# A change to a kernel

A Trainium2 kernel in raw Bass. Each change is traced through the code before it is run; then its result is given, and at the end why.

## The inputs

From the reference program:

~~~python
D_MODEL = 2048
BATCH = 1
SEQ = 256
DEPTH = 1
PLE_DIM = 256
D_FF = 5632
EPS = 1e-6
MLA_HEADS = 8
QK_NOPE = 128
QK_ROPE = 64
QK_HEAD = QK_NOPE + QK_ROPE
V_HEAD = 128
Q_LORA = 512
KV_LORA = 256
ROPE_BASE = 10000.0
Q_BLOCK = 128
MLA_OUT = MLA_HEADS * V_HEAD
MLA_IN = Q_LORA + KV_LORA + QK_ROPE
RWKV_HEAD = 64
RWKV_HEADS = 16
RWKV_DIM = RWKV_HEADS * RWKV_HEAD
DECAY_LORA = 64
AAA_LORA = 64
GATE_LORA = 128
GN_EPS = 64e-5
RWKV_IN = 3 * RWKV_DIM + DECAY_LORA + AAA_LORA + GATE_LORA
D_MIX = MLA_OUT + RWKV_DIM
D_IN = MLA_IN + RWKV_IN
kernel_name = "hymba_mla_rwkv7_macaron_ple"
~~~

The reference program's inputs, by name, type and shape:

~~~text
x: float32 [1, 256, 2048]
p: float32 [1, 1, 256, 256]
norm_ffn1: float32 [1, 2048]
w1_gate: float32 [1, 2048, 5632]
w1_up: float32 [1, 2048, 5632]
w1_down: float32 [1, 5632, 2048]
norm_mix: float32 [1, 2048]
w_in: float32 [1, 2048, 4160]
q_a_norm: float32 [1, 512]
w_q_b: float32 [1, 512, 1536]
kv_a_norm: float32 [1, 256]
w_kv_b: float32 [1, 256, 2048]
q_norm: float32 [1, 192]
k_norm: float32 [1, 192]
mu_shift: float32 [1, 3328]
w0: float32 [1, 1024]
w_w2: float32 [1, 64, 1024]
a0: float32 [1, 1024]
w_a2: float32 [1, 64, 1024]
w_g2: float32 [1, 128, 1024]
k_k: float32 [1, 1024]
k_a: float32 [1, 1024]
r_k: float32 [1, 16, 64]
ln_x_w: float32 [1, 1024]
ln_x_b: float32 [1, 1024]
w_out: float32 [1, 2048, 2048]
norm_ffn2: float32 [1, 2048]
w2_gate: float32 [1, 2048, 5632]
w2_up: float32 [1, 2048, 5632]
w2_down: float32 [1, 5632, 2048]
norm_ple: float32 [1, 2048]
w_ple_gate: float32 [1, 2048, 2048]
w_ple_proj: float32 [1, 256, 2048]
~~~

## The kernel

This version passes the check below. Parts that the changes do not touch are left out, as marked.

~~~python
from collections import namedtuple
from contextlib import ExitStack
import numpy as np
import concourse.bass as bass
from concourse import mybir
F32 = mybir.dt.float32
F32R = mybir.dt.float32r
U32 = mybir.dt.uint32
ALU = mybir.AluOpType
ACT = mybir.ActivationFunctionType
X_AXIS = mybir.AxisListType.X
P = 128
SEQ, D, FF, PLE = 256, 2048, 5632, 256
TT = SEQ // P
KD = D // P
HEADS, NOPE, ROPE, VH = 8, 128, 64, 128
# ... lines 17 to 20 left out
RH, RN = 16, 64
# ... lines 22 to 26 left out
CHUNK = 64
NCHUNK = SEQ // CHUNK
COLS = 512
BLK = 2048
NFF = FF // COLS
FKT = COLS // P
RAW, WHI, WLO = 3, 3, 2
# ... lines 34 to 36 left out
WIN_CHUNKS = [(0, Q_LORA), (Q_LORA, KV_LORA + ROPE), (MLA_IN + 3 * RD, LORA)] + \
             [(MLA_IN + COLS * j, COLS) for j in (0, 2, 4, 1, 3, 5)]
NEARLY = 3
QB = WIN + 4 * NEARLY
KVB = QB + HEADS * QK // COLS
WIN2 = KVB + 2
# ... lines 43 to 48 stand in the diff
def win_block(ci):
    return WIN + 4 * ci if ci < NEARLY else WIN2 + 4 * (ci - NEARLY)
def block_width(n):
# ... lines 52 to 90 left out
def hybrid_layer(nc, table, w, out):
    where = constant_table()[1]
    ctx = ExitStack()
    with ctx:
# ... lines 95 to 110 left out
        whi = sb("whi", [P, WHI, BLK], F32R)
        wlo = sb("wlo", [P, WLO, BLK], F32R)
        x = sb("x_resid", [P, TT, D])
        xT_hi = sb("xT_hi", [P, KD, SEQ], F32R)
        xT_lo = sb("xT_lo", [P, KD, SEQ], F32R)
        HT = base[0]
        hT_hi = sb("hT_hi", [P, FKT, SEQ], F32R)
        hT_lo = sb("hT_lo", [P, FKT, SEQ], F32R)
# ... lines 119 to 173 left out
        vv = sb("vv", [P, TT, 256])
# ... lines 175 to 180 left out
        X = sb("X", [P, 8, CHUNK], at=HT)
# ... lines 182 to 185 left out
        AB = sb("AB", [P, 8, 2 * CHUNK])
        AK = sb("AK", [P, 8, 2 * CHUNK])
        Y = sb("Y", [P, 8, RN])
        W1T = sb("W1T", [P, 2, TT, P])
        U = sb("U", [P, TT, 256])
        S = sb("S", [P, 2, RN])
        SP = sb("SP", [P, 2, RN])
        oo = sb("oo", [P, TT, 256])
        tmp = sb("tmp", [P, TT, 256])
        og = sb("og", [P, TT, 256])
# ... lines 196 to 223 left out
        PS = ctx.enter_context(nc.psum_tensor("PS", [P, 8, COLS], F32))
        ident = const("ident")
# ... lines 226 to 232 left out
        hi_ready, lo_ready, block_used = map(sem, ("hi_ready", "lo_ready", "block_used"))
# ... lines 234 to 250 left out
        PT_ready, attended, ho_ready, head_hi, heads_out = map(sem, ("PT_ready", "attended", "ho_ready", "head_hi", "heads_out"))
# ... lines 252 to 255 left out
        norm_used, front_ready, v_handed, turned, AR_a, AR_v = map(
# ... lines 257 to 259 left out
        ab_done, ak_done, ab_ready, ak_ready = map(sem, ("ab_done", "ak_done", "ab_ready", "ak_ready"))
        xinit, inv_q, inv_qs, inv_x = map(sem, ("xinit", "inv_q", "inv_qs", "inv_x"))
        low_ready, up_ready = sem("low_ready"), sem("up_ready")
        y_done, y_ready, w1_done, w1_ready, w2_done, w2_ready = map(
            sem, ("y_done", "y_ready", "w1_done", "w1_ready", "w2_done", "w2_ready"))
        ws_done, u_ready, rs_done, rs_copied, ds_done, s_ready, ou_done, ou_read = map(
            sem, ("ws_done", "u_ready", "rs_done", "rs_copied", "ds_done", "s_ready", "ou_done", "ou_read"))
        o_ready, o_turned = sem("o_ready"), sem("o_turned")
        proj_evac, p_loaded, p_turned, p_hi, p_ready, gate_ready, y_added, stored, first_tile_done = map(
            sem, ("proj_evac", "p_loaded", "p_turned", "p_hi", "p_ready", "gate_ready", "y_added", "stored", "first_tile_done"))
        block = ctx.enter_context(nc.Block())
        def f32(t):
            return t.bitcast(F32)
        READ_FFN1, READ_OUT, READ_FFN2 = 2, 2 + 4 * NFF, 6 + 4 * NFF
        def load_block(sp, n, src, it=0):
            kt, c = src.shape[1], src.shape[2]
            if n >= RAW:
                sp.wait_ge(lo_ready, n - RAW + 1 + 12 * it)
            sp.dma_start(raw[:, n % RAW, 0:kt * c].rearrange("p (k c) -> p k c", k=kt), src).then_inc(
                raw_loaded[n % RAW], 16)
        def split_hi(act, n, it=0):
            if n >= BLOCKS:
                return
            wd = block_width(n)
            act.wait_ge(raw_loaded[n % RAW], 16 * (n // RAW + 1) + 64 * it)
            if n >= WHI:
                act.wait_ge(block_used, n - WHI + 1 + 12 * it)
            nc.scalar.activation(whi[:, n % WHI, 0:wd], raw[:, n % RAW, 0:wd], ACT.Copy).then_inc(hi_ready, 1)
        def split_lo(dve, n, it=0):
            if n >= BLOCKS:
                return
            wd = block_width(n)
            dve.wait_ge(hi_ready, n + 1 + 12 * it)
            if n >= WLO:
                dve.wait_ge(block_used, n - WLO + 1 + 12 * it)
            nc.vector.tensor_tensor(wlo[:, n % WLO, 0:wd], raw[:, n % RAW, 0:wd], f32(whi[:, n % WHI, 0:wd]),
                                    ALU.subtract).then_inc(lo_ready, 1)
        def products(pe, n, hi, lo, kts, banks, cols, first, last, it=0):
            pe.wait_ge(lo_ready, n + 1 + 12 * it)
            wd = cols * len(banks)
            for j, kt in enumerate(kts):
                for t in range(TT):
                    for g in range(len(banks)):
                        acc = PS[:, banks[g][t], 0:cols]
                        c = slice(j * wd + g * cols, j * wd + (g + 1) * cols)
                        st, en = first and j == 0, last and j == len(kts) - 1
                        a, b = hi[:, kt, t * P:(t + 1) * P], lo[:, kt, t * P:(t + 1) * P]
                        nc.tensor.matmul(acc, a, whi[:, n % WHI, c], start=st, stop=False)
                        nc.tensor.matmul(acc, a, wlo[:, n % WLO, c], start=False, stop=False)
                        ins = nc.tensor.matmul(acc, b, whi[:, n % WHI, c], start=False, stop=en)
            ins.then_inc(block_used, 1)
# ... lines 311 to 325 left out
        def xT_parts_hi(act, k, units):
            for u in units:
                act.wait_ge(xT_turned, 8 * k + u + 1)
                for j in range(2):
                    kt = 2 * u + j
                    ins = nc.scalar.activation(xT_hi[:, kt, :], PS[:, turn_bank(k, u), j * SEQ:(j + 1) * SEQ], ACT.Copy,
                                               scale=gains[:, 16 * k + kt:16 * k + kt + 1])
                ins.then_inc(xT_hi_ready, 1)
        def xT_parts_lo(dve, k, units):
            for u in units:
                dve.wait_ge(xT_hi_ready, 8 * k + u + 1)
                for j in range(2):
                    kt = 2 * u + j
# ... lines 339 to 347 left out
        def h_turn(pe, f, i, it=0, b=6):
# ... lines 349 to 356 left out
        def down(pe, f, n, i, it=0, last=False, turn_next=False):
# ... lines 358 to 368 left out
        def first_products(pe):
            for j in range(FKT):
                pe.wait_ge(first_lo_ready if j < FKT // 2 else lo_ready, 1)
# ... lines 372 to 377 left out
            ins.then_inc(block_used, 1)
        def pe_columns(pe, f, n, i, it=0, turn_next=False):
# ... lines 380 to 386 left out
        def pe_ffn(pe, f, B):
# ... lines 388 to 396 left out
            if f == 0:
# ... lines 398 to 400 left out
                nc.tensor.transpose(PS[:, 7, 0:70], gain_rows[:, :], ident[0:70, 0:70]).then_inc(gains_turned, 1)
# ... lines 402 to 407 left out
        def silu(act, f, B, it=0):
            act.wait_ge(block_used, B + 4 + 12 * it)
# ... lines 410 to 412 left out
        def hT_part_hi(act, f, i, it=0, dst=None, b=6):
            act.wait_ge(h_turned, NFF * f + i + 1 + it)
            nc.scalar.activation((dst or hT_hi)[:, :, :].rearrange("p (b j) s -> p b (j s)", b=2), PS[:, b:b + 2, :],
                                 ACT.Copy).then_inc(hT_hi_ready, 1)
        def act_start(act):
            nc.scalar.activation(gate_step[:, 2:3], gains[:, 0:1], ACT.Copy).then_inc(table_loaded, 1)
            xT_parts_hi(act, 0, (0, 1))
            act.wait_ge(raw_loaded[0], 16)
            for c, done in ((slice(0, BLK // 2), first_hi_ready), (slice(BLK // 2, BLK), hi_ready)):
                nc.scalar.activation(whi[:, 0, c], raw[:, 0, c], ACT.Copy).then_inc(done, 1)
# ... lines 423 to 457 left out
        def hidden(dve, f, n, i, it=0):
            dve.wait_ge(silu_ready, NFF * f + i + 1 + it)
            dve.wait_ge(block_used, n + 12 * it)
# ... lines 461 to 464 left out
        def hT_part_lo(dve, f, i, it=0, dst=None, hi=None, b=6):
            dve.wait_ge(hT_hi_ready, NFF * f + i + 1 + it)
# ... lines 467 to 475 stand in the diff
            ins.then_inc(banks_read, 1)
        def dve_start(dve):
            xT_parts_lo(dve, 0, (0, 1))
            for c, begun, done in ((slice(0, BLK // 2), first_hi_ready, first_lo_ready), (slice(BLK // 2, BLK), hi_ready, lo_ready)):
                dve.wait_ge(begun, 1)
                nc.vector.tensor_tensor(wlo[:, 0, c], raw[:, 0, c], f32(whi[:, 0, c]), ALU.subtract).then_inc(done, 1)
# ... lines 482 to 484 left out
        def dve_columns(dve, f, n, i, it=0):
# ... lines 486 to 529 left out
        CHUNK_BANKS = [(4, 5), (6, 7)]
# ... lines 531 to 612 left out
        def z_out(act, ci):
            act.wait_ge(block_used, win_block(ci) + 4)
            cols = WIN_CHUNKS[ci][1]
# ... lines 616 to 622 left out
        def act_w_in(act):
            xT_parts_hi(act, 1, (4, 5))
            def lat_hi_parts(kts):
                for kt in kts:
                    dst = hT_hi[:, kt, :] if kt < 4 else kvT_hi[:, kt - 4, :]
                    ins = nc.scalar.activation(dst, PS[:, kt // 2, (kt % 2) * SEQ:(kt % 2 + 1) * SEQ], ACT.Copy,
                                               scale=gains[:, 64 + kt:65 + kt])
# ... lines 630 to 655 left out
            for j in range(3):
                act.wait_ge(block_used, QB + j + 1)
# ... lines 658 to 662 left out
            for half in range(2):
                act.wait_ge(block_used, KVB + half + 1)
                for g in range(2):
                    for t in range(TT):
                        c = (2 * half + g) * COLS
                        ins = nc.scalar.activation(kv[:, t, c:c + COLS], PS[:, 4 * half + 2 * g + t, :], ACT.Copy,
                                                   scale=rstd[:, 10 + t:11 + t])
# ... lines 670 to 718 left out
        def factor(dve, col, n, per_dim):
# ... lines 720 to 732 left out
        def dve_w_in(dve, front, with_decay):
            xT_parts_lo(dve, 1, (4, 5))
            def lat_lo_parts(kts):
                dve.wait_ge(lat_hi, 1 + kts[0] // 4)
                for kt in kts:
                    hi, lo = (hT_hi, hT_lo) if kt < 4 else (kvT_hi, kvT_lo)
# ... lines 739 to 882 left out
        def act_exps(act, it):
            for i, sc in enumerate((sc0, sc1)):
                act.wait_ge(neg_max, 2 * it + i + 1)
                for hh in range(4):
                    ins = nc.scalar.activation(sc[:, hh, :], sc[:, hh, :], ACT.Exp, bias=mx[:, i, hh:hh + 1],
                                               scale=ssq[:, 0, i, 4 * it + hh:4 * it + hh + 1], accum_out=den[:, i, hh:hh + 1])
# ... lines 889 to 919 left out
        def dve_q(dve):
            dve.wait_ge(q_squares, 2 * HEADS)
            nc.vector.tensor_scalar(ssq[:, 0, :, :], ssq[:, 0, :, :], 1.0 / QK, EPS, ALU.mult, ALU.add).then_inc(qk_var, 1)
# ... lines 923 to 940 left out
        GROUPS = RH // 4
# ... lines 942 to 960 left out
        def pool_aux(pool):
# ... lines 962 to 984 left out
            pool.wait_ge(block_used, QB + 3)
# ... lines 986 to 1004 left out
        def pool_rwkv(pool):
# ... lines 1006 to 1013 left out
            def finish(r):
                pool.wait_ge(out_centred, r + 1)
                if r:
                    pool.wait_ge(heads_out, 2 + r)
                g.tensor_tensor(og[:, :, :], oo[:, :, :], bc_t(lnc[:, 0, :]), ALU.mult).then_inc(norm_used, 1)
# ... lines 1019 to 1027 left out
                g.tensor_tensor(og[:, :, :], og[:, :, :], out_gate(r), ALU.mult).then_inc(o_ready, 1)
# ... lines 1029 to 1043 left out
        def gate_loads(engine, r):
            gc, wl3 = GC[r % 2], WL[r % 2]
            cols = bass.ds(256 * r, 256)
            for k, (m, b) in enumerate((("w_w2", "w0"), ("w_a2", "a0"))):
                engine.dma_start(wl3[0:64, k, :], w[m][:, cols]).then_inc(loaded(r)[0], 16)
                engine.dma_start(wl3[64:65, k, :], w[b][cols].unsqueeze(0)).then_inc(loaded(r)[0], 16)
            engine.dma_start(wl3[:, 2, :], w["w_g2"][:, cols]).then_inc(loaded(r)[0], 16)
            for k, name in enumerate(("k_k", "k_a", "r_k")):
                v = w[name] if name != "r_k" else w[name].rearrange("h n -> (h n)")
                engine.dma_start(gc[:, k, :], v[cols].unsqueeze(0).broadcast_to([P, 256])).then_inc(loaded(r)[0], 16)
        def norm_loads(sp, r):
            for k, name in enumerate(("ln_x_w", "ln_x_b")):
                sp.dma_start(lnc[:, k, :], w[name][bass.ds(256 * r, 256)].unsqueeze(0).broadcast_to([P, 256])).then_inc(norm_loaded, 16)
        def sp_rwkv(sp):
            sp.wait_ge(block_used, WOUT)
            sp.wait_ge(z_stored, 48)
            z_loads(sp, 1)
            gate_loads(sp, 1)
            sp.wait_ge(attended, 2)
            norm_loads(sp, 0)
            for r in range(1, GROUPS):
                if r < GROUPS - 1:
                    sp.wait_ge(z_stored, 96)
                    sp.wait_ge(v_handed, r)
                    sp.wait_ge(bonus_ready, r)
                    sp.wait_ge(front_ready, 4 * r)
                    z_loads(sp, r + 1)
                    gate_loads(sp, r + 1)
                sp.wait_ge(norm_used, r)
                norm_loads(sp, r)
            sp.wait_ge(lora_out, 5 * GROUPS)
            sp.wait_ge(bonus_ready, GROUPS)
        LOADS = 16 * (3 + 5 + 3)
        INV = LEVELS[1:]
# ... lines 1078 to 1090 left out
        def pe_gates(pe, r, part):
# ... lines 1092 to 1100 left out
            for t in range(TT):
# ... lines 1102 to 1108 left out
                elif part == 3:
# ... lines 1110 to 1113 left out
                elif part == 4:
                    pe.wait_ge(exps_ready, 5 * r + 3)
                    ins = nc.tensor.matmul(two, lora_t[:, 2, t * P:(t + 1) * P], wl3[:, 2, :], start=True, stop=True)
# ... lines 1117 to 1123 stand in the diff
                pe.wait_ge(AR_a, 3 * r + 1)
            if k == 3 and r:
                pe.wait_ge(rs_copied, 3 * r)
            for pr in range(2):
                for t in range(TT):
                    ins = nc.tensor.transpose(PS[:, TURN_BANKS[k], (2 * pr + t) * P:(2 * pr + t + 1) * P],
                                              (alpha, R_, B_, Kd)[k][:, t, pr * P:(pr + 1) * P], ident)
            ins.then_inc(turned, 1)
        def half(k):
            return slice(k * CHUNK, (k + 1) * CHUNK)
        def head(t, pr, par):
            return 4 * t + 2 * pr + par, slice((2 * pr + par) * RN, (2 * pr + par + 1) * RN)
        def score_products(bank, left):
            for t in range(TT):
                for pr in range(2):
                    for c in range(2):
                        for par in range(2):
                            tokens = slice(t * P + c * CHUNK, t * P + (c + 1) * CHUNK)
# ... lines 1142 to 1153 left out
        def by_chunks(bank, s, out_col, a, a_cols, b, start=True, stop=True):
            for c in range(2):
                ins = nc.tensor.matmul(PS[half(c), bank, out_col:out_col + CHUNK], a[half(c), s, a_cols], b[half(c)],
                                       start=start, stop=stop)
            return ins
        def pe_inverse(pe, r, levels):
            for n in levels:
                last = n == len(INV) - 1
                for h in range(2):
                    pe.wait_ge(low_ready, 9 * r + (1 if n == 0 else 2 * n + h))
                    for s, *_ in systems(4 * h, 4 * h + 4):
                        ins = by_chunks(HALF_BANKS[h][0], s, (s % 4) * CHUNK, AB, half(0), XT[:, s, :])
# ... lines 1166 to 1168 left out
                for h in range(2):
                    pe.wait_ge(inv_qs, 10 * r + 2 * n + h + 1)
                    pe.wait_ge(up_ready, 11 * r + (1 if n == 0 else 2 * n + h))
                    for s, *_ in systems(4 * h, 4 * h + 4):
# ... lines 1173 to 1185 stand in the diff
            pe.wait_ge(v_handed, r + 1)
            for s, t, pr, par in systems():
                sy, cc = head(t, pr, par)
                ins = by_chunks(0, sy, t * 256 + cc.start, AK, half(0), vv[:, t, cc])
            ins.then_inc(y_done, 1)
        def act_y(act, r):
# ... lines 1192 to 1202 stand in the diff
                    for c in range(2):
                        for par in range(2):
                            sy, cc = head(t, pr, par)
                            ins = nc.tensor.matmul(PS[half(par), 4 + c, (2 * pr + t) * CHUNK:(2 * pr + t + 1) * CHUNK],
                                                   alpha[half(c), t, cc], X[half(c), sy, :], start=True, stop=True)
            ins.then_inc(w1_done, 1)
            if nxt is not None:
                pe.wait_ge(exps_ready, 5 * nxt + 5)
# ... lines 1211 to 1216 stand in the diff
                    for pr, par, out_cols, cc in pairs:
# ... lines 1218 to 1233 stand in the diff
                        pe.wait_ge(w2_ready, 2 * r + 1)
                    for pr, par, out_cols, cc in pairs:
# ... lines 1236 to 1248 stand in the diff
                    turn(pe, nxt, 0)
# ... lines 1250 to 1270 stand in the diff
            pe_inverse(pe, 0, EARLY)
            for it in range(GROUPS):
                nxt = it + 1 if it < GROUPS - 1 else None
                pe_inverse(pe, it, LATER)
                if it:
                    pe_out(pe, it - 1)
# ... lines 1277 to 1287 stand in the diff
            act.wait_ge(lora_out, GATE_PARTS * r + part + 1)
            one, two = PS[:, gate_bank(r, 0), :], PS[:, gate_bank(r, 1), :]
            if part == 0:
                for src, dst in ((one, fr(r).sigw), (two, fr(r).aa)):
                    nc.scalar.activation(dst[:, :, :], tiles(src), ACT.Tanh, scale=0.5).then_inc(gates_ready, 1)
            elif part == 1:
                nc.scalar.activation(fr(r).pinv[:, :, :], tiles(one), ACT.Exp, bias=const("half_from_inv"), scale=-1.0).then_inc(exps_ready, 1)
# ... lines 1295 to 1300 left out
            else:
                if r >= 3:
                    act.wait_ge(o_ready, r - 2)
                nc.scalar.activation(out_gate(r), tiles(two), ACT.Copy).then_inc(exps_ready, 1)
        def act_alpha(act, r):
            act.wait_ge(turned, 4 * r + 1)
            nc.scalar.activation(ART[:, :, :, 0, :], PS[:, 3, :].rearrange("p (a t c) -> p a t c", a=2, t=TT), ACT.Copy).then_inc(AR_a, 1)
        def act_scores(act, r, before):
            act.wait_ge(turned, 4 * r + 3)
            nc.scalar.activation(BT[:, :, :], PS[:, 3, :].rearrange("p (a c) -> p a c", a=2), ACT.Copy).then_inc(AR_a, 1)
            act.wait_ge(turned, 4 * r + 4)
            nc.scalar.activation(KT[:, :, :], PS[:, 2, :].rearrange("p (a c) -> p a c", a=2), ACT.Copy).then_inc(AR_a, 1)
# ... lines 1313 to 1318 stand in the diff
                act_gates(act, r + 1, part)
        def act_square_key(act, r):
            act.wait_ge(kk_scaled, r + 1)
            nc.scalar.activation(tmp[:, :, :], fr(r).kk[:, :, :], ACT.Square).then_inc(kk_squared, 1)
        def act_square_out(act, r):
            act.wait_ge(out_centred, r + 1)
            nc.scalar.activation(tmp[:, :, :], oo[:, :, :], ACT.Square).then_inc(out_squared, 1)
        def act_inverse(act, r, levels):
            for n in levels:
                l = INV[n]
                for h in range(2):
                    act.wait_ge(inv_q, 10 * r + 2 * n + h + 1)
                    nc.scalar.activation(even_cols(Q[:, 4 * h:4 * h + 4, :], l),
                                         even_cols(PS[:, HALF_BANKS[h][0], 0:256].rearrange("p (s c) -> p s c", s=4), l),
                                         ACT.Copy).then_inc(inv_qs, 1)
                if n == 3 and 0 < r < GROUPS - 1:
# ... lines 1335 to 1338 left out
                    act_square_key(act, 1)
                if n == 0 and r:
# ... lines 1341 to 1360 stand in the diff
                    act.wait_ge(s_ready, 3 * r + c)
                    for pr in range(2):
                        ins = nc.scalar.activation(SP[:, pr, :], S[:, pr, :], ACT.Copy, scale=pc[:, r % 2, pr, c:c + 1])
                    ins.then_inc(decayed, 1)
# ... lines 1365 to 1381 stand in the diff
            z_out(act, NCH - 1)
            act_heads_hi(act)
            act_inverse(act, 0, EARLY)
            for it in range(GROUPS):
                nxt = it + 1 if it < GROUPS - 1 else None
                act_inverse(act, it, LATER)
                act_state(act, it, nxt)
                if nxt is not None:
# ... lines 1390 to 1395 stand in the diff
            def chain(ins):
                link(dve, ins)
# ... lines 1398 to 1439 left out
            def with_decay(r, k):
                aa, sigw, pin, pinv, pex, kk, bb, k2, tmn = fr(r)
                o, a, b = ((alpha, pex, kk[:, :, :]), (R_, pin, ZZ[r % 2][:, :, 0, :]), (B_, pinv, bb[:, :, :]), (Kd, pinv, k2[:, :, :]))[k]
                v.tensor_tensor(o[:, :, :], a[:, :, :], b, ALU.mult).then_inc(front_ready, 1)
# ... lines 1444 to 1449 left out
            def scores(r):
# ... lines 1451 to 1460 left out
                v.copy_predicated(odd_cols(X[:, :, :], 1), joins(1, 0, 8), odd_cols(AB[:, :, 0:CHUNK], 1)).then_inc(up_ready, 1)
                dve.wait_ge(up_ready, 11 * r + 1)
                flip(XT, X, 0, 8).then_inc(low_ready, 1)
# ... lines 1464 to 1466 left out
            def inverse(r, levels, nxt, before, heads=False):
                for n in levels:
                    l, last = INV[n], n == len(INV) - 1
                    for h in range(2):
# ... lines 1471 to 1474 left out
                        if last:
                            v.copy_predicated(odd_cols(X[:, mine, :], l), joins(l, 0, 4), odd_cols(src, l)).then_inc(up_ready, 1)
                        else:
                            v.copy_predicated(even_cols(XT[:, mine, :], l), joins(l, 1, 4), even_cols(src, l)).then_inc(low_ready, 1)
                            dve.wait_ge(low_ready, 9 * r + 2 * n + h + 2)
                            flip(X, XT, 4 * h, 4 * h + 4).then_inc(up_ready, 1)
                        if r and (n, h) == (2, 1):
                            front(r, "bonus")
                        if nxt is not None and h == 1:
                            for step in {2: ("key", "key share"), 3: ("key sum", "own key"), 4: ("unit key",)}[n]:
# ... lines 1485 to 1490 stand in the diff
                        if before is not None and (n, h) == (0, 1):
                            out_spread(before)
                            front(r, "read")
                        if before is not None and (n, h) == (1, 1):
                            front(r, "read gain")
                            front(r, "read sum")
            def state(r, nxt):
                dve.wait_ge(w2_ready, 2 * r + 2)
                for c in range(NCHUNK):
                    rows = slice((c % 2) * CHUNK, (c % 2 + 1) * CHUNK)
                    if c:
                        u = U[rows, c // 2, :].rearrange("p (pr par n) -> p par pr n", pr=2, par=2)
                        dve.wait_ge(ws_done, 3 * r + c)
                        v.tensor_tensor(u, u, PS[rows, 4:6, 0:P].rearrange("p b (pr n) -> p b pr n", pr=2),
                                        ALU.subtract).then_inc(u_ready, 1)
                    if nxt is not None and c:
                        with_decay(nxt, c - 1 if c < NCHUNK - 1 else NCHUNK - 1)
                    if c < NCHUNK - 1:
                        dve.wait_ge(ds_done, 3 * r + c + 1)
                        if c == 0:
                            v.tensor_tensor(S[:, :, :], PS[:, 0, 0:P].rearrange("p (pr n) -> p pr n", pr=2),
                                            pc[:, r % 2, :, 0:1].broadcast_to([P, 2, RN]), ALU.mult).then_inc(s_ready, 1)
                        else:
                            dve.wait_ge(decayed, 2 * r + c)
                            for pr in range(2):
                                ins = v.scalar_tensor_tensor(S[:, pr, :], PS[:, 0, pr * RN:(pr + 1) * RN], pc[:, r % 2, pr, c:c + 1],
                                                             SP[:, pr, :], ALU.mult, ALU.add)
                            ins.then_inc(s_ready, 1)
# ... lines 1519 to 1533 stand in the diff
                o_ = oo[:, :, :]
                chain(v.reduce_sum(hsg[:, 0, :], by_head(o_), axis=X_AXIS))
                chain(v.tensor_scalar(hsg[:, 0, :], hsg[:, 0, :], 1.0 / RN, None, ALU.mult))
                v.tensor_tensor(by_head(o_), by_head(o_), per_head(hsg[:, 0, :]), ALU.subtract).then_inc(out_centred, 1)
            def out_spread(r):
                if r == GROUPS - 1:
                    dve.wait_ge(out_centred, r + 1)
                    tt(tmp[:, :, :], oo[:, :, :], oo[:, :, :], ALU.mult)
# ... lines 1542 to 1544 left out
                v.tensor_scalar(hsg[:, 1, :], hsg[:, 1, :], 1.0 / RN, GN_EPS, ALU.mult, ALU.add).then_inc(out_var, 1)
            def out_last(r):
                dve.wait_ge(norm_used, r + 1)
                dve.wait_ge(out_pow, r + 1)
                tt(by_head(og[:, :, :]), by_head(og[:, :, :]), per_head(hsg[:, 1, :]), ALU.mult)
                tt(og[:, :, :], og[:, :, :], bonus[:, r % 2, :, :], ALU.add)
                dve.wait_ge(exps_ready, 5 * r + 5)
# ... lines 1552 to 1558 stand in the diff
            chain(v.memset(Q[:, :, :], 0.0))
            reads_out(0)
            scores(0)
            inverse(0, EARLY, None, None, True)
            for it in range(GROUPS):
                nxt = it + 1 if it < GROUPS - 1 else None
                inverse(it, LATER, nxt, None)
                state(it, nxt)
                if nxt is not None:
# ... lines 1568 to 1570 left out
                if nxt is not None:
                    scores(nxt)
                    out_centre(it)
# ... lines 1574 to 1581 stand in the diff
            return w[name].rearrange("(k p) n -> p k n", p=P)[:, k0:k1, c:c + n]
        def last_products(pe):
            n = GATE + 15
            pe.wait_ge(lo_ready, n + 1)
            for t in range(TT):
                for j in range(4):
                    acc, c = PS[:, CHUNK_BANKS[1][t], :], slice(j * COLS, (j + 1) * COLS)
                    a, b = xT_hi[:, 12 + j, t * P:(t + 1) * P], xT_lo[:, 12 + j, t * P:(t + 1) * P]
# ... lines 1590 to 1592 left out
                ins.then_inc((first_tile_done, block_used)[t], 1)
        @block.sync
        def _(sp):
            sp.dma_start(ident, table[:, 0:P]).then_inc(ident_loaded, 16)
# ... lines 1597 to 1619 left out
            def w_in_loads(chunks):
                for ci in chunks:
                    c, n = WIN_CHUNKS[ci]
                    for s in range(4):
                        load_block(sp, win_block(ci) + s, cols_of("w_in", c, n, 4 * s, 4 * s + 4))
            w_in_loads(range(NEARLY))
            for j in range(3):
                load_block(sp, QB + j, cols_of("w_q_b", j * COLS, COLS, 0, 4))
# ... lines 1628 to 1638 stand in the diff
            for j in range(4):
                for s in range(4):
                    load_block(sp, GATE + 4 * j + s, cols_of("w_ple_gate", j * COLS, COLS, 4 * s, 4 * s + 4))
# ... lines 1642 to 1645 left out
            for k, (t, c) in enumerate(LAST_PIECES):
# ... lines 1647 to 1650 left out
        def _(pool):
# ... lines 1652 to 1658 left out
            pool.wait_ge(heads_out, 2 + GROUPS)
# ... lines 1660 to 1664 left out
        def _(pe):
            pe.wait_ge(ident_loaded, 16)
            pe.wait_ge(gain_loaded, 16)
            nc.tensor.transpose(PS[:, 7, 0:16], gain_rows[0:16, :], ident[0:16, 0:16]).then_inc(gains_turned, 1)
            pe_ffn(pe, 0, FFN1)
# ... lines 1670 to 1676 stand in the diff
                if n == 14:
                    pe.wait_ge(banks_read, READ_OUT + 3)
                    turn_x(pe, 2, range(2))
                if n == 8:
                    pe.wait_ge(p_loaded, 16)
                    for kt in range(2):
                        for t in range(TT):
                            ins = nc.tensor.transpose(PS[:, 0, kt * SEQ + t * P:kt * SEQ + (t + 1) * P], p_in[:, t, kt * P:(kt + 1) * P], ident)
                    ins.then_inc(p_turned, 1)
            pe.wait_ge(p_ready, 1)
# ... lines 1687 to 1692 left out
            for j in range(4):
                if j >= 2:
                    pe.wait_ge(gate_ready, j - 1)
                for s in range(4):
# ... lines 1697 to 1704 left out
                    else:
                        products(pe, GATE + 4 * j + s, xT_hi, xT_lo, range(4 * s, 4 * s + 4), [CHUNK_BANKS[j % 2]], COLS, s == 0, s == 3)
                    if j == 0 and s < 2:
                        turn_x(pe, 3, (2 * s + 4, 2 * s + 5))
        @block.scalar
        def _(act):
            act.wait_ge(banks_read, 1)
# ... lines 1712 to 1718 stand in the diff
                    nc.scalar.activation(hT_hi[:, 0:2, :], PS[:, 0, :].rearrange("p (k s) -> p k s", k=2), ACT.Copy).then_inc(p_hi, 1)
            act.wait_ge(block_used, WOUT + 16)
            xT_parts_hi(act, 2, range(2))
            for half in range(2):
                split_hi(act, PROJ + half + 2)
                act.wait_ge(block_used, PROJ + half + 1)
# ... lines 1725 to 1730 left out
            def gate_out(j):
                act.wait_ge(block_used, GATE + 4 * j + 4)
                if j >= 2:
                    act.wait_ge(y_added, j - 1)
                for t in range(TT):
                    ins = nc.scalar.activation(gate_s[:, j % 2, t, :], PS[:, CHUNK_BANKS[j % 2][t], :], ACT.Sigmoid,
                                               scale=rstd[:, 6 + t:7 + t])
# ... lines 1738 to 1749 left out
            for t, c in LAST_PIECES:
                act.wait_ge((first_tile_done, block_used)[t], (1, GATE + 16)[t])
                nc.scalar.activation(gate_s[:, 1, t, c.start - D + COLS:c.stop - D + COLS],
                                     PS[:, CHUNK_BANKS[1][t], c.start - D + COLS:c.stop - D + COLS],
                                     ACT.Sigmoid, scale=rstd[:, 6 + t:7 + t]).then_inc(gate_ready, 1)
        @block.vector
        def _(dve):
            dve.wait_ge(gains_turned, 1)
            nc.vector.tensor_copy(gains[:, 0:16], PS[:, 7, 0:16]).then_inc(banks_read, 1)
# ... lines 1759 to 1773 stand in the diff
            dve_ffn(dve, 1, FFN2)
            def add_y(j):
                dve.wait_ge(gate_ready, j + 1)
                c = slice(j * COLS, (j + 1) * COLS)
                link(dve, nc.vector.tensor_tensor(gate_s[:, j % 2, :, :], gate_s[:, j % 2, :, :], proj[:, :, c], ALU.mult))
                nc.vector.tensor_tensor(x[:, :, c], x[:, :, c], gate_s[:, j % 2, :, :], ALU.add).then_inc(y_added, 1)
            for s in range(16):
                split_lo(dve, GATE + s + 1)
# ... lines 1782 to 1788 left out
            for k, (t, c) in enumerate(LAST_PIECES):
# ... lines 1790 to 1792 left out
                nc.vector.tensor_tensor(x[:, t, c], x[:, t, c], g, ALU.add).then_inc(y_added, 1)
# ... lines 1794 to 1813 left out
~~~

## The check

Each version is built for the chip and then run in the instruction-level simulator with its race detector on. The run must end, and the outputs must be finite and agree with the reference within bounds. A version can fail by a data race, a semaphore race, a deadlock, NaN or inf, wrong values, a read of memory that it has not written, or a refusal by the build. The simulator fills memory that was never written with NaN and refuses most reads of bytes that still belong to an earlier tile.

## Change 1, to the kernel above

~~~diff
--- before.py
+++ after.py
@@ -43,6 +43,7 @@
 LATE = 4 * (len(WIN_CHUNKS) - NEARLY)
 WOUT = WIN2 + LATE
 PROJ = WOUT + 16
+OUT_ORDER = [(0, 0), (0, 1), (1, 0), (1, 1), (0, 2), (0, 3), (1, 2), (1, 3)] + [(j, s) for j in (2, 3) for s in range(4)]
 FFN2 = PROJ + 2
 GATE = FFN2 + FFN_BLOCKS
 BLOCKS = GATE + 16
@@ -467,9 +468,9 @@
             nc.vector.tensor_tensor((dst or hT_lo)[:, :, :].rearrange("p (b j) s -> p b (j s)", b=2), PS[:, b:b + 2, :],
                                     f32((hi or hT_hi)[:, :, :]).rearrange("p (b j) s -> p b (j s)", b=2),
                                     ALU.subtract).then_inc(hT_ready, 1)
-        def update_x(dve, n, j, factor, it=0):
+        def update_x(dve, n, j, factor, it=0, b=None):
             dve.wait_ge(block_used, n + 1 + 12 * it)
-            b = 4 + 2 * (j % 2)
+            b = 4 + 2 * (j % 2) if b is None else b
             for t in range(TT):
                 ins = nc.vector.scalar_tensor_tensor(x[:, t, j * COLS:(j + 1) * COLS], PS[:, b + t, :], factor,
                                                      x[:, t, j * COLS:(j + 1) * COLS], ALU.mult, ALU.add)
@@ -1117,7 +1118,13 @@
             ins.then_inc(lora_out, 1)
         def systems(lo=0, hi=8):
             return [(s, s // 4, (s // 2) % 2, s % 2) for s in range(lo, hi)]
-        TURN_BANKS, READ_BANKS = (3, 0, 3, 2), (1, 2)
+        TURN_BANKS = (3, 0, 3, 2)
+        def read_banks(r):
+            return (1, 7) if r == GROUPS - 1 else (1, 2)
+        def inner(r, t):
+            return (6, 256 * t) if r == GROUPS - 1 else (6 + t, 0)
+        def out_bank(r):
+            return 1 if r >= GROUPS - 2 else 3
         def turn(pe, r, k):
             pe.wait_ge(front_ready, 4 * r + k + 1)
             if k == 2:
@@ -1173,13 +1180,15 @@
                         a, b = (Q, X) if last else (X, Q)
                         ins = by_chunks(HALF_BANKS[h][1], s, (s % 4) * CHUNK, a, half(0), b[:, s, :])
                     ins.then_inc(inv_x, 1)
+                if r == GROUPS - 1 and n in STEPS_LEVELS:
+                    w_out_steps(pe, *STEPS_LEVELS[n])
                 if n == len(INV) - 2:
                     pe_y(pe, r)
-        def own_tokens(pe, t):
+        def own_tokens(pe, r, t):
             for pr in range(2):
                 for par in range(2):
                     sy, cc = head(t, pr, par)
-                    ins = by_chunks(6 + t, sy, cc.start, AB, half(1), U[:, t, cc], start=False, stop=(pr, par) == (1, 1))
+                    ins = by_chunks(inner(r, t)[0], sy, inner(r, t)[1] + cc.start, AB, half(1), U[:, t, cc], start=False, stop=(pr, par) == (1, 1) and (t == 1 or r < GROUPS - 1))
             ins.then_inc(ou_done, 1)
         def pe_y(pe, r):
             pe.wait_ge(ak_ready, 2 * r + 2)
@@ -1192,11 +1201,13 @@
             act.wait_ge(y_done, r + 1)
             nc.scalar.activation(Y[:, :, :].rearrange("p s c -> p (s c)"), PS[:, 0, :], ACT.Copy).then_inc(y_ready, 1)
         def pe_state(pe, r, nxt):
+            if nxt is None:
+                w_out_steps(pe, *STEPS_Y)
             pe.wait_ge(y_ready, r + 1)
             for t in range(TT):
                 pe.wait_ge(up_ready, 11 * r + 10 + t)
                 for s, _, pr, par in systems(4 * t, 4 * t + 4):
-                    ins = by_chunks(6 + t, s, head(t, pr, par)[1].start, X, half(0), Y[:, s, :])
+                    ins = by_chunks(inner(r, t)[0], s, inner(r, t)[1] + head(t, pr, par)[1].start, X, half(0), Y[:, s, :])
                 ins.then_inc(w2_done, 1)
             for t in range(TT):
                 for pr in range(2):
@@ -1211,6 +1222,8 @@
             for c in range(NCHUNK):
                 t, rows = c // 2, half(c % 2)
                 pairs = [(pr, par, slice(pr * RN, (pr + 1) * RN), head(t, pr, par)[1]) for pr in range(2) for par in range(2)]
+                if nxt is None and c in STEPS_S:
+                    w_out_steps(pe, *STEPS_S[c])
                 if c:
                     pe.wait_ge(w1_ready, r + 1)
                     pe.wait_ge(s_ready, 3 * r + c)
@@ -1218,16 +1231,20 @@
                         ins = nc.tensor.matmul(PS[rows, 4 + par, out_cols], W1T[half(par), pr, t, rows], S[half(par), pr, :],
                                                start=True, stop=True)
                     ins.then_inc(ws_done, 1)
+                if c == 1 and nxt is None:
+                    pe.wait_ge(heads_out, 2 + r)
                 if c == 2:
                     pe.wait_ge(rs_copied, 3 * r + 1)
                 for pr, par, _, cc in pairs if c else ():
-                    ins = nc.tensor.matmul(PS[rows, READ_BANKS[par], (2 * t + pr) * RN:(2 * t + pr + 1) * RN],
+                    ins = nc.tensor.matmul(PS[rows, read_banks(r)[par], (2 * t + pr) * RN:(2 * t + pr + 1) * RN],
                                            ART[half(par), pr, t, 1, rows], S[half(par), pr, :], start=True, stop=True)
                 if c % 2:
                     ins.then_inc(rs_done, 1)
                 if c < NCHUNK - 1:
                     for pr, par, out_cols, cc in pairs:
                         nc.tensor.matmul(PS[half(par), 0, out_cols], Kd[rows, t, cc], vv[rows, t, cc], start=pr == 0, stop=False)
+                    if nxt is None and c in STEPS_U:
+                        w_out_steps(pe, *STEPS_U[c])
                     if c:
                         pe.wait_ge(u_ready, 3 * r + c)
                     else:
@@ -1236,13 +1253,14 @@
                         ins = nc.tensor.matmul(PS[half(par), 0, out_cols], B_[rows, t, cc], U[rows, t, cc], start=False, stop=pr == 1)
                     ins.then_inc(ds_done, 1)
                 if c < 2:
-                    pe.wait_ge(w2_ready, 2 * r + c + 1)
+                    pe.wait_ge(w2_ready, 2 * r + (2 if nxt is None else c + 1))
                     for pr in range(2):
                         for par in range(2):
                             sy, cc = head(c, pr, par)
-                            by_chunks(6 + c, sy, cc.start, AK, half(1), vv[:, c, cc], start=(pr, par) == (0, 0), stop=False)
+                            by_chunks(inner(r, c)[0], sy, inner(r, c)[1] + cc.start, AK, half(1), vv[:, c, cc],
+                                      start=(pr, par) == (0, 0) and inner(r, c)[1] == 0, stop=False)
                 if c == 2:
-                    own_tokens(pe, 0)
+                    own_tokens(pe, r, 0)
                 if nxt is not None and c == 2:
                     if r:
                         pe.wait_ge(heads_out, 2 + r)
@@ -1250,21 +1268,46 @@
             if nxt is not None:
                 turn(pe, nxt, 1)
                 turn(pe, nxt, 2)
+            if nxt is None:
+                w_out_steps(pe, *STEPS_OWN)
             pe.wait_ge(u_ready, 3 * r + 3)
-            own_tokens(pe, 1)
+            own_tokens(pe, r, 1)
             if nxt is not None:
                 turn(pe, nxt, 3)
         def pe_out(pe, r):
             pe.wait_ge(o_ready, r + 1)
             if r + 2 < GROUPS:
                 pe.wait_ge(exps_ready, 5 * r + 15)
+            elif r + 2 == GROUPS:
+                pe.wait_ge(ak_ready, 2 * GROUPS)
+            else:
+                pe.wait_ge(heads_out, 1 + GROUPS)
             for pr in range(2):
                 for t in range(TT):
-                    ins = nc.tensor.transpose(PS[:, 3, (2 * pr + t) * P:(2 * pr + t + 1) * P], og[:, t, pr * P:(pr + 1) * P], ident)
+                    ins = nc.tensor.transpose(PS[:, out_bank(r), (2 * pr + t) * P:(2 * pr + t + 1) * P], og[:, t, pr * P:(pr + 1) * P], ident)
             ins.then_inc(o_turned, 1)
+        OUT_BANKS = [(2, 3), (6, 7), (4, 5), (6, 7)]
         def w_out_block(pe, n):
-            j, s = n // 4, n % 4
-            products(pe, WOUT + n, xT_hi, xT_lo, range(4 * s, 4 * s + 4), [CHUNK_BANKS[j % 2]], COLS, s == 0, s == 3)
+            j, s = OUT_ORDER[n]
+            products(pe, WOUT + n, xT_hi, xT_lo, range(4 * s, 4 * s + 4), [OUT_BANKS[j]], COLS, s == 0, s == 3)
+        def w_out_steps(pe, lo, hi):
+            for k in range(lo, hi):
+                n, m = k // 24, k % 24
+                j, s = OUT_ORDER[n]
+                if m == 0:
+                    pe.wait_ge(hi_ready, WOUT + n + 1)
+                if m == 16:
+                    pe.wait_ge(lo_ready, WOUT + n + 1)
+                i, t = (m // 4, (m // 2) % 2) if m < 16 else ((m - 16) // 2, m % 2)
+                kt, c = 4 * s + i, slice(i * COLS, (i + 1) * COLS)
+                a = (xT_lo if m < 16 and m % 2 else xT_hi)[:, kt, t * P:(t + 1) * P]
+                b = (whi[:, (WOUT + n) % WHI, c] if m < 16 else wlo[:, (WOUT + n) % WLO, c])
+                ins = nc.tensor.matmul(PS[:, OUT_BANKS[j][t], 0:COLS], a, b, start=s == 0 and i == 0 and m % 2 == 0 and m < 16,
+                                       stop=False)
+                if m == 23:
+                    ins.then_inc(block_used, 1)
+        STEPS_SCORES, STEPS_LEVELS, STEPS_Y = (0, 7), {0: (7, 11), 1: (11, 14), 2: (14, 16)}, (16, 18)
+        STEPS_U, STEPS_S, STEPS_OWN, STEPS_REST = {1: (20, 22), 2: (24, 26)}, {1: (18, 20), 2: (22, 24), 3: (26, 28)}, (28, 30), (30, 72)
         def pe_rwkv(pe):
             pe_scores(pe, 0)
             pe.wait_ge(z_evac, NCH)
@@ -1277,11 +1320,12 @@
                 pe_state(pe, it, nxt)
                 if nxt is not None:
                     pe_scores(pe, nxt)
+                    if nxt == GROUPS - 1:
+                        w_out_steps(pe, *STEPS_SCORES)
                     pe_inverse(pe, nxt, EARLY)
-            w_out_block(pe, 0)
-            w_out_block(pe, 1)
+            w_out_steps(pe, *STEPS_REST)
             pe_out(pe, GROUPS - 1)
-            w_out_block(pe, 2)
+            w_out_steps(pe, 72, 96)
         def tiles(a):
             return a.rearrange("p (t c) -> p t c", t=TT)
         def act_gates(act, r, part):
@@ -1313,6 +1357,9 @@
             if before is not None:
                 act.wait_ge(ou_done, 2 * before + 2)
             nc.scalar.activation(X[:, :, :], const("ident_chunk").unsqueeze(1).broadcast_to([P, 8, CHUNK]), ACT.Copy).then_inc(xinit, 1)
+            if r == GROUPS - 1:
+                act.wait_ge(front_ready, 4 * GROUPS)
+                split_hi(act, WOUT)
             act.wait_ge(*loaded(r))
             nc.scalar.activation(vv[:, :, :], ZZ[r % 2][:, :, 2, :], ACT.Copy).then_inc(v_handed, 1)
             for part in ahead(r, -1):
@@ -1341,20 +1388,20 @@
                     act_square_out(act, r - 1)
                 if n == len(INV) - 2:
                     act_y(act, r)
-                if r == GROUPS - 1 and n == 2:
-                    act.wait_ge(front_ready, 4 * GROUPS)
-                    split_hi(act, WOUT)
                 if r == GROUPS - 1 and n == 4:
                     act.wait_ge(bonus_ready, GROUPS)
                     split_hi(act, WOUT + 1)
         def act_state(act, r, nxt):
+            if nxt is None:
+                act_out(act, r - 1)
             for t in range(TT):
-                act.wait_ge(w2_done, 2 * r + t + 1)
-                nc.scalar.activation(U[:, t, :], PS[:, 6 + t, 0:256], ACT.Copy, scale=-1.0).then_inc(w2_ready, 1)
+                b, col = inner(r, t)
+                act.wait_ge(w2_done, 2 * r + (2 if nxt is None else t + 1))
+                nc.scalar.activation(U[:, t, :], PS[:, b, col:col + 256], ACT.Copy, scale=-1.0).then_inc(w2_ready, 1)
             act.wait_ge(w1_done, r + 1)
             nc.scalar.activation(W1T[:, :, :, :].rearrange("p a t (c n) -> p c (a t) n", c=2),
                                  PS[:, 4:6, 0:256].rearrange("p c (x n) -> p c x n", x=4), ACT.Copy).then_inc(w1_ready, 1)
-            if r:
+            if r and nxt is not None:
                 act_out(act, r - 1)
             for c in range(1, NCHUNK):
                 if c < NCHUNK - 1:
@@ -1365,17 +1412,23 @@
                 if c % 2:
                     act.wait_ge(rs_done, 2 * r + c // 2 + 1)
                     tokens = half(1) if c == 1 else slice(0, P)
-                    nc.scalar.activation(oo[tokens, c // 2, :].rearrange("p (pr par n) -> p par pr n", pr=2, par=2),
-                                         PS[tokens, 1:3, (c // 2) * P:(c // 2 + 1) * P].rearrange("p b (pr n) -> p b pr n", pr=2),
-                                         ACT.Copy).then_inc(rs_copied, 1)
+                    into, cols = oo[tokens, c // 2, :].rearrange("p (pr par n) -> p par pr n", pr=2, par=2), slice((c // 2) * P, (c // 2 + 1) * P)
+                    if nxt is None:
+                        for par in range(2):
+                            ins = nc.scalar.activation(into[:, par, :, :], PS[tokens, read_banks(r)[par], cols].rearrange("p (pr n) -> p pr n", pr=2),
+                                                       ACT.Copy)
+                        ins.then_inc(rs_copied, 1)
+                    else:
+                        nc.scalar.activation(into, PS[tokens, 1:3, cols].rearrange("p b (pr n) -> p b pr n", pr=2),
+                                             ACT.Copy).then_inc(rs_copied, 1)
                 if c == 3:
-                    act.wait_ge(ou_done, 2 * r + 1)
+                    act.wait_ge(ou_done, 2 * r + (2 if nxt is None else 1))
                     nc.scalar.activation(oo[half(0), 0, :], PS[half(0), 6, 0:256], ACT.Copy).then_inc(rs_copied, 1)
                 if nxt is not None and c == 2:
                     act_alpha(act, nxt)
         def act_out(act, r):
             act.wait_ge(o_turned, r + 1)
-            nc.scalar.activation(xT_hi[:, bass.ds(2 * r + HEADS, 2), :], PS[:, 3, :].rearrange("p (a s) -> p a s", a=2),
+            nc.scalar.activation(xT_hi[:, bass.ds(2 * r + HEADS, 2), :], PS[:, out_bank(r), :].rearrange("p (a s) -> p a s", a=2),
                                  ACT.Copy).then_inc(head_hi, 1)
         def act_rwkv(act):
             act_scores(act, 0, None)
@@ -1390,6 +1443,7 @@
                     act_scores(act, nxt, it)
                     act_inverse(act, nxt, EARLY)
             split_hi(act, WOUT + 2)
+            split_hi(act, WOUT + 3)
             act_out(act, GROUPS - 1)
         def dve_rwkv(dve):
             v = nc.vector
@@ -1485,6 +1539,8 @@
                                 front(nxt, step)
                         elif n in LATER[1:] and h == 1:
                             dve.wait_ge(front_ready, 4 * GROUPS)
+                            if last:
+                                out_lo(r - 1)
                             split_lo(dve, WOUT + n - LATER[1])
                         if heads and h == 1:
                             dve_heads_lo(dve, n)
@@ -1519,15 +1575,16 @@
                     if c == 0 and nxt is not None:
                         front(nxt, "learned")
                         dve.wait_ge(exps_ready, 5 * nxt + 5)
-                    if c == 1 and r:
+                    if c == 1 and r and nxt is not None:
                         out_lo(r - 1)
                     if c == 2 and nxt is not None:
                         with_decay(nxt, 2)
             def add_inner(r, t):
-                dve.wait_ge(rs_copied, 3 * r + t + 1)
-                dve.wait_ge(ou_done, 2 * r + t + 1)
+                dve.wait_ge(rs_copied, 3 * r + (3 if r == GROUPS - 1 else t + 1))
+                dve.wait_ge(ou_done, 2 * r + (2 if r == GROUPS - 1 else t + 1))
                 tokens = half(1) if t == 0 else slice(0, P)
-                v.tensor_tensor(oo[tokens, t, :], oo[tokens, t, :], PS[tokens, 6 + t, 0:256], ALU.add).then_inc(ou_read, 1)
+                b, col = inner(r, t)
+                v.tensor_tensor(oo[tokens, t, :], oo[tokens, t, :], PS[tokens, b, col:col + 256], ALU.add).then_inc(ou_read, 1)
             def out_centre(r):
                 dve.wait_ge(ou_read, 2 * r + 2)
                 dve.wait_ge(rs_copied, 3 * r + 3)
@@ -1552,7 +1609,7 @@
                 v.tensor_tensor(og[:, :, :], og[:, :, :], out_gate(r), ALU.mult).then_inc(o_ready, 1)
             def out_lo(r):
                 dve.wait_ge(head_hi, 3 + r)
-                v.tensor_tensor(xT_lo[:, bass.ds(2 * r + HEADS, 2), :], PS[:, 3, :].rearrange("p (a s) -> p a s", a=2),
+                v.tensor_tensor(xT_lo[:, bass.ds(2 * r + HEADS, 2), :], PS[:, out_bank(r), :].rearrange("p (a s) -> p a s", a=2),
                                 f32(xT_hi[:, bass.ds(2 * r + HEADS, 2), :]), ALU.subtract).then_inc(heads_out, 1)
             dve_w_in(dve, front, with_decay)
             dve.wait_ge(block_used, QB + 3)
@@ -1574,8 +1631,9 @@
                     inverse(nxt, EARLY, None, it)
             out_centre(GROUPS - 1)
             out_spread(GROUPS - 1)
+            split_lo(dve, WOUT + 2)
             out_last(GROUPS - 1)
-            split_lo(dve, WOUT + 2)
+            split_lo(dve, WOUT + 3)
             out_lo(GROUPS - 1)
         LAST_PIECES = [(0, slice(D - COLS, D)), (1, slice(D - COLS, D - COLS // 2)), (1, slice(D - COLS // 2, D))]
         def cols_of(name, c, n, k0, k1):
@@ -1628,11 +1686,10 @@
             for j in range(2):
                 load_block(sp, KVB + j, cols_of("w_kv_b", 2 * j * COLS, 2 * COLS, 0, 2))
             w_in_loads(range(NEARLY, NCH))
-            for j in range(4):
-                for s in range(4):
-                    if (j, s) == (0, 2):
-                        sp_rwkv(sp)
-                    load_block(sp, WOUT + 4 * j + s, cols_of("w_out", j * COLS, COLS, 4 * s, 4 * s + 4))
+            for n, (j, s) in enumerate(OUT_ORDER):
+                if n == 2:
+                    sp_rwkv(sp)
+                load_block(sp, WOUT + n, cols_of("w_out", j * COLS, COLS, 4 * s, 4 * s + 4))
             for j in range(2):
                 load_block(sp, PROJ + j, cols_of("w_ple_proj", 2 * j * COLS, 2 * COLS, 0, 2))
             ffn_loads(FFN2, "w2_gate", "w2_up", "w2_down")
@@ -1670,7 +1727,7 @@
             pe_w_in(pe)
             pe_rwkv(pe)
             pe.wait_ge(heads_out, 2 + GROUPS)
-            for n in range(3, 16):
+            for n in range(4, 16):
                 if n in (8, 12):
                     pe.wait_ge(banks_read, READ_OUT + n // 4 - 1)
                 w_out_block(pe, n)
@@ -1712,7 +1769,7 @@
             act_ffn(act, 0, FFN1)
             act_w_in(act)
             act_rwkv(act)
-            for s in range(1, 16):
+            for s in range(2, 16):
                 split_hi(act, WOUT + s + 2)
                 if s == 8:
                     act.wait_ge(p_turned, 1)
@@ -1759,15 +1816,15 @@
             dve.wait_ge(banks_read, 1)
             dve_ffn(dve, 0, FFN1)
             dve_rwkv(dve)
-            for j in range(4):
-                for s in range(4):
-                    if 4 * j + s >= 2:
-                        split_lo(dve, WOUT + 4 * j + s + 1)
-                    if 4 * j + s == 9:
-                        dve.wait_ge(p_hi, 1)
-                        nc.vector.tensor_tensor(hT_lo[:, 0:2, :], PS[:, 0, :].rearrange("p (k s) -> p k s", k=2), f32(hT_hi[:, 0:2, :]),
-                                                ALU.subtract).then_inc(p_ready, 1)
-                update_x(dve, WOUT + 4 * j + 3, j, 1.0)
+            for n in range(16):
+                if n >= 3:
+                    split_lo(dve, WOUT + n + 1)
+                if n == 9:
+                    dve.wait_ge(p_hi, 1)
+                    nc.vector.tensor_tensor(hT_lo[:, 0:2, :], PS[:, 0, :].rearrange("p (k s) -> p k s", k=2), f32(hT_hi[:, 0:2, :]),
+                                            ALU.subtract).then_inc(p_ready, 1)
+                if OUT_ORDER[n][1] == 3:
+                    update_x(dve, WOUT + n, OUT_ORDER[n][0], 1.0, b=OUT_BANKS[OUT_ORDER[n][0]][0])
             split_lo(dve, PROJ + 1)
             xT_parts_lo(dve, 2, range(2))
             split_lo(dve, PROJ + 2)
~~~

### Trace

Step 1. The hunks, in order.
- `OUT_ORDER` reorders the w_out blocks: (0,0),(0,1),(1,0),(1,1),(0,2),(0,3),(1,2),(1,3), then j=2 and j=3.
- `update_x` takes a bank argument.
- `read_banks(3)` is (1,7), `inner(3,t)` is bank 6 at column 256t, and `out_bank` is 1 for r>=2.
- `pe_inverse`, `pe_state` and `pe_rwkv` gain `w_out_steps` for r=3.
- `own_tokens` and the `AK` products change start and stop flags.
- `pe_state` gains a wait on heads_out and a stronger w2_ready.
- `pe_out` gains waits on ak_ready and heads_out.
- `OUT_BANKS` is (2,3),(6,7),(4,5),(6,7).
- Scalar: `split_hi(WOUT)` moves to `act_scores`, `act_out(2)` to the head of `act_state(3)`, the bank copies change, and `split_hi(WOUT+3)` is added.
- Vector: `out_lo(2)` moves into the last inverse level, `add_inner` waits for more, and the splits of WOUT+2 and +3 move.
- Sync loads follow `OUT_ORDER`; the tail loops shift their bounds.

Step 2. Step arithmetic. Steps 0..23 are block 0 (banks 2,3), 24..47 block 1 (2,3), 48..71 block 2 (j=1, banks 6,7), 72..95 block 3 (6,7). In each block m=0..15 uses `whi` after `hi_ready, WOUT+n+1`. m=16..23 uses `wlo` after `lo_ready, WOUT+n+1`. Start is set at m=0 (t=0) and m=2 (t=1) when s==0: steps 0, 2, 48 and 50. Each bank thus gets one start, and the products add up to hi*hi, lo*hi and hi*lo per k and t. Blocks 0..3 read only k tiles 0..7, the MLA heads, and PE has passed `heads_out` 4 at `2 + r` in `pe_state(2)`. The arithmetic is right.

Step 3. Do the moved splits deadlock? With GROUPS=4, `act_scores(3)` waits front_ready 16, which state(2) on Vector supplies at its c=3. That needs ws_done, issued by PE in `pe_state(2)`, so it is reachable. The Vector lines name blocks by `WOUT + n - LATER[1]`; splitting blocks 0 and 1 fits levels 3 and 4. Step 16 needs lo_ready WOUT+1, available after level 3. Step 24 needs hi_ready WOUT+2, from level 4 on Scalar. Neither waits on a later PE step.

Step 4. `out_lo(2)` at level 4, h=1 waits head_hi 5, from `act_out(2)` at the head of `act_state(3)`, which waits o_turned 3 from `pe_out(2)`. PE reaches `pe_out(2)` after its last inverse products, which Vector has already consumed by then. PE then waits heads_out 5 at c==1, which `out_lo(2)` supplies. No cycle. Whatever aliases `whi` slot WOUT%WHI lies in left-out lines, so the earlier `split_hi(WOUT)` cannot be settled beyond its kept front_ready guard.

Step 5. Bank 6 holding both token tiles. The W2 products each start and finish in one matmul; Scalar reads both tiles only after `w2_done` 2r+2. PE then waits w2_ready 2r+2. The first `AK` product pair (columns 0..) has start on both partition halves, so the whole bank's bits are clear. The tile at 256 uses start=False and overwrites, and `own_tokens` adds. This follows the PSUM page of the Trainium skill: `first_mm` clears the whole bank on the written quadrants, and later matmuls overwrite where bits are clear. Values are right. Scalar's bank 6 read and Vector's `add_inner` both wait ou_done 2r+2, so neither overlaps `own_tokens(1)`.

Step 6. Banks 1 and 7 for the state reads. Bank 1 held `pe_out(2)`; Scalar reads it in `act_out(2)`, Vector in `out_lo(2)`, and `pe.wait_ge(heads_out, 2 + r)` = 5 covers both. `pe_out(3)` into bank 1 waits o_ready 4, which lies behind `out_centre(3)` and its wait on rs_copied 12. Closed by that chain.

Step 7. Who last reads banks 6 and 7 before step 48 overwrites them? Readers in group 3: Scalar's copy of bank 7 (`read_banks(r)[par]`, c=3), Scalar's copy of bank 6 (`oo[half(0), 0, :]`), and Vector's `add_inner(3,0)` and `add_inner(3,1)`, which read `PS[tokens, b, col:col + 256]` with b=6, columns 0..255 and 256..511.

Vector may start only after `rs_copied` 3*3+3 = 12, the increment of Scalar's last bank 6 copy. The next Scalar instruction after that is `split_hi(act, WOUT + 2)`.

Step 8. What does PE wait for after `own_tokens(pe, r, 1)`? `w_out_steps(pe, *STEPS_REST)` runs 30..71. Step 40 (block 1, m=16) waits lo_ready WOUT+2, given by `split_lo(WOUT+1)` in the inverse, before state(3). Step 48 (block 2, m=0) waits hi_ready WOUT+3 and writes bank 6 with start=True.

That hi_ready increment comes from `split_hi(WOUT+2)`, whose waits are raw_loaded and block_used WOUT. The Sync load of WOUT+2 waits lo_ready WOUT, lora_out 20 and bonus_ready 4. None of these follows `add_inner(3, t)`. Scalar's own reads do precede the increment on its strict FIFO queue, so banks 6 and 7 are guarded against Scalar.

Step 9. Could another wait carry the Vector read to PE? `ou_read` is incremented by `add_inner` and waited on in `out_centre`, on Vector itself. The first PE wait depending on Vector work after `add_inner` is step 64 (m=16 of block 2): lo_ready WOUT+3, from `split_lo(dve, WOUT + 2)` placed after `out_spread`. Steps 48..63 have already written bank 6 (t=0: m=0,1,4,5,8,9,12,13) by then. Vector's two reads of bank 6 and these eight PE writes have no happens-before edge. Scalar's long split probably lets Vector read first in time, but that is not an order. The PSUM page of the Trainium skill names same bank × quadrant access by two engines a collision with no arbitration.

Step 10. The tail. PE resumes with blocks 4..15. `update_x` fires at n=5 (bank 2), 7 (bank 6), 11 (bank 4) and 15 (bank 6). j=3 starts at n=12 behind banks_read READ_OUT+2, covering j=1's read of 6,7. j=2 uses banks 4,5, whose state reads end before heads_out 6. Scalar splits from WOUT+4 and Vector from WOUT+4, without gap or repeat. `pe_out(3)`, `act_out(3)` and `out_lo(3)` resolve: `split_lo(WOUT+3)` needs block_used WOUT+2, given at step 47. No hang there.

Step 11. Weighing. Arithmetic, bank sharing, block counts and waits hold where printed. The one open fault is step 48: a PE write of bank 6 ordered after Scalar but not after Vector's `add_inner` reads. The missing edge is independent of schedule, and the Scalar and PE lines that could supply it are printed. The forecast is that the race detector reports PSUM bank 6.

Verdict before the run: it fails with a data race (chance of passing: 10 in 100).

### Result

The version failed with a data race.

~~~text
PsumBankConflict: PSUM bank conflict (core 0): PE WRITE(PS) and the earlier DVE READ(PS) both use PSUM bank 6, partitions 0-31, and nothing orders them: the earlier instruction is DVE instruction #662 and engine PE is only synchronized with DVE instructions through #660.
Prior Instruction I-8972 : DVE TensorTensor wait:S[ou_done]>=8 out=[dt.float32@oo_120_set+256:[[512, 128], [1, 256]]] in=[dt.float32@oo_120_set+256:[[512, 128], [1, 256]], dt.float32@PS_set+3328:[[4096, 128], [1, 256]]] op=AluOpType.add  update:S[ou_read]++1
Current Instruction I-4876 :  PE Matmult wait:S[hi_ready]>=176 out=[dt.float32@PS_set+3072:[[4096, 128], [1, 512]]] in=[dt.float32r@whi_50_set+2048:[[6144, 128], [1, 512]], dt.float32r@xT_hi_53_set:[[4096, 128], [1, 128]]] start_tensor_calc=True stop_tensor_calc=False tile_size=(128, 128) tile_position=(0, 0) 
~~~

## Trying a fix

Step 9 found it: DVE #662 is `add_inner(3, 1)`, reading bank 6 from column 256; the matmul waiting for `hi_ready` 176 is step 48. PE needs an edge after both reads: `ou_read` reaching `2 * GROUPS`, placed directly before that overwrite.

~~~diff
--- before.py
+++ after.py
@@ -1297,4 +1297,6 @@
                 if m == 0:
                     pe.wait_ge(hi_ready, WOUT + n + 1)
+                if k == 48:
+                    pe.wait_ge(ou_read, 2 * GROUPS)
                 if m == 16:
                     pe.wait_ge(lo_ready, WOUT + n + 1)
~~~

Each group raises `ou_read` twice, so 8 covers both last reads of bank 6. Those reads need `rs_copied` 12 and `ou_done` 8, whose PE products precede step 48, so the wait closes no cycle. Bank 7 stays ordered through Scalar, and banks 4 and 5 through `u_ready` and `w1_ready`. The remaining risk is a fault in the tail that this conflict hid, perhaps in left-out lines. Chance of passing: 86 in 100.

The patched version passed the check.

The run confirms the cause: with PE waiting for `ou_read` 8 before step 48, the conflict is gone and no other fault shows; the patched version was not run on a chip. The calls of `add_inner` stand in left-out lines, so the count of two for each group was inferred from the wait for `2 * r + 2` in `out_centre`; the pass bears it out. This cures the fault and gives up only the overlap of steps 48 to 63 with `add_inner`; step 64 already waited for later Vector work. Scalar's wait for the same count before `split_hi(act, WOUT + 2)` would also carry the edge, through `hi_ready`; that was not tried.

## Why change 1 failed

The deciding rule, on the PSUM page of the Trainium skill and enforced by the check: two engines on one bank × quadrant must be ordered, whatever the columns.

In the kernel before the change, blocks 0 to 3 used `CHUNK_BANKS[0]` = (4, 5). Banks 6 and 7 came only after `heads_out` 2 + GROUPS, which Vector's `out_lo(3)` completes after `add_inner` has read both banks.

By the same page a chip would suffer wherever the two overlap.

The trace in hindsight. The trace's forecast was right, for the right cause. Steps 7 to 9 decided it.

Step 4 is false in "which Vector has already consumed by then": `pe_out(2)` waits only for `o_ready` 3 and `ak_ready` 8, so PE can reach it before Vector takes the last level's products. Its finding of no cycle stands.

Step 4's `whi` aliasing and, in step 3, the levels that `LATER` names for Vector's `split_lo` rested on left-out lines. The patched version's pass in the simulator shows no other fault that the check meets, including deadlock from the moved splits and the shared bank 6.

To carry over. When a change gives a later matmul a PSUM bank that other engines read or write, check that PE's waits, directly or through another engine, order it after each engine's last access in the quadrants it writes; a wait fed by Scalar's later work does not cover Vector's reads of the same bank unless that work is itself ordered after them.
